# A change to a kernel

A Trainium2 kernel in raw Bass. Each change is traced through the code before it is run; then its result is given, and at the end why.

## The inputs

From the reference program:

~~~python
D_MODEL = 1024
BATCH = 1
SEQ = 1024
DEPTH = 2
GRID_W = 64
CTX_LEN = 256
MIX_WIDTH = 2 * D_MODEL
S5_WIDTH = MIX_WIDTH // 2
RG_WIDTH = MIX_WIDTH - S5_WIDTH
IN_WIDTH_EVEN = 2 * S5_WIDTH + 2 * RG_WIDTH
S5_GROUP = 16
S5_GROUPS = S5_WIDTH // S5_GROUP
S5_STATE = 64
S5_CHUNK = 128
RG_HEADS = 4
RG_HEAD_DIM = RG_WIDTH // RG_HEADS
RG_C = 8.0
CONV_W = 4
ML_WIDTH = MIX_WIDTH
IN_WIDTH_ODD = 2 * ML_WIDTH
ML_HEADS = 4
ML_HEAD_DIM = ML_WIDTH // ML_HEADS
ML_QKV_BLOCK = 4
ML_CHUNK = 64
EPS = 1e-6
kernel_name = 'hybrid_s5_rglru_mlstm_prefix_dit'
~~~

The reference program's inputs, by name, type and shape:

~~~text
x: float32 [1, 1024, 1024]
c: float32 [1, 1024]
ctx: float32 [1, 256, 1024]
c_ctx: float32 [1024]
norm_g: float32 [2, 1024]
mod_w: float32 [2, 1024, 3072]
mod_b: float32 [2, 3072]
final_g: float32 [1024]
e_w_in: float32 [1, 1024, 4096]
e_w_out: float32 [1, 2048, 1024]
s5_a_re: float32 [1, 2, 64, 64]
s5_a_im: float32 [1, 2, 64, 64]
s5_log_dt: float32 [1, 2, 64]
s5_b_re: float32 [1, 2, 64, 64, 16]
s5_b_im: float32 [1, 2, 64, 64, 16]
s5_c_re: float32 [1, 2, 64, 16, 64]
s5_c_im: float32 [1, 2, 64, 16, 64]
s5_d: float32 [1, 1024]
s5_glu_w: float32 [1, 1024, 1024]
s5_glu_b: float32 [1, 1024]
rg_conv_w: float32 [1, 4, 1024]
rg_conv_b: float32 [1, 1024]
rg_wa: float32 [1, 2, 4, 256, 256]
rg_ba: float32 [1, 2, 1024]
rg_wx: float32 [1, 2, 4, 256, 256]
rg_bx: float32 [1, 2, 1024]
rg_lam: float32 [1, 2, 1024]
o_w_in: float32 [1, 1024, 4096]
o_w_out: float32 [1, 2048, 1024]
ml_conv_w: float32 [1, 4, 2048]
ml_conv_b: float32 [1, 2048]
ml_wq: float32 [1, 512, 4, 4]
ml_wk: float32 [1, 512, 4, 4]
ml_wv: float32 [1, 512, 4, 4]
ml_w_if: float32 [1, 2, 3, 2048, 8]
ml_b_if: float32 [1, 2, 8]
ml_norm_g: float32 [1, 2048]
ml_skip: float32 [1, 2048]
~~~

## The kernel

This version passes the check below. Parts that the changes do not touch are left out, as marked.

~~~python
import math
from contextlib import ExitStack
import concourse.bass as bass
import concourse.mybir as mybir
F32 = mybir.dt.float32
F32R = mybir.dt.float32r
ALU = mybir.AluOpType
ACT = mybir.ActivationFunctionType
AX = mybir.AxisListType
P = 128
BANK = 512
D = 1024
DT = D // P
CTX, LAT = 256, 1024
TOK = CTX + LAT
# ... lines 16 to 19 left out
G, ST, HC = 64, 64, 16
T = 8
NJ = TOK // T
NJC = CTX // T
GB = 4
NB = G // GB
SL = T + 2
LAG = 2 * T - 1
PARTS = [(0, 0), (0, 1), (1, 0)]
RH, RD = 4, 256
# ... lines 30 to 59 left out
MID_SIGNALS = {"h_low": ("diag0", 1), "diag_ready": ("h_low", DT), "u_wh": ("mod0_in0", 16), "scale_row0": ("mod0_in1", 16), "u_wl": ("mod_cols", 1), "u_wd": ("sq_sum", DT - 1), "u_last": ("u_wd", 2),
    "h_back": ("mod_row", 5), "h_back2": ("par_ready", 2), "scale_row": ("scale0", 1), "sq_total": ("u_last", DT), "sq_added": ("h_back", 5), "ss_mm1": ("u_wl", DT - 2),
    "xcv_stored0": ("mod0_in2", 16), "z_stored0": ("mod0_in3", 16), "z_stored1": ("mod0_in4", 16),
    "gs_w0": ("u_w0", 64), "gs_w1": ("u_w1", 64), "glu_g0": ("rows_in", 16 * 15), "glu_g1": ("x_in", 16 * 5), "y_high": ("par_t", 3),
    "y_low": ("csig", 1), "ao_high": ("h_back2", 3), "ao_low": ("s5_nat", 1), "bo_high": ("s5_at", 1), "bo_low": ("s5_bct", 4),
    "glu_wh": ("s5_bt", 16), "glu_wl": ("s5_ct", 16), "eo_wh": ("s5_dt", 1), "eo_wl": ("s5_dar", 1), "xt_in0": ("s5_mag", 1),
# ... lines 66 to 72 stand in the diff
    "bn": ("u_stored0", 64), "rs": ("u_stored1", 64),
    "mod1_row": ("scan", 4 * NJ + 1), "mod1_cols": ("scan_v", 4 * NJ + 1), "cs_wide": ("al_ready", 1),
    "gsel_zero": ("mod1_row", 2), "gsel_ready": ("bi_zero", 1), "gquad_ready": ("cs_wide", 2), "gates_spread": ("mod1_cols", 1)}
def build(nc, A, out):
    with ExitStack() as ctx:
# ... lines 78 to 85 left out
        def sem(name):
            name = lineage(name)[0]
            if name not in sems:
                sems[name] = ctx.enter_context(nc.semaphore(name))
            return sems[name]
        def past(name, n):
            return sem(name), n + lineage(name)[1]
# ... lines 93 to 96 left out
        def mm(o, lhsT, rhs, k, n):
            return nc.tensor.matmul(o, lhsT, rhs, start=(k == 0), stop=(k == n - 1))
        AR0 = -(-nc.sbuf_base // 32) * 32
        AR = sb("arena", 47520)
        ps = ctx.enter_context(nc.psum_tensor("ps", [P, 8, BANK], F32))
        psf = ps[:, :, :].rearrange("p b c -> p (b c)")
        ps3 = [psf[:, 3 * s * BANK:3 * s * BANK + TOK] for s in range(2)]
        def at(o, n):
            return AR[:, o:o + n]
        HTo, XTo, WZo, YTo, RB = 0, 10240, 10240, 20480, 30848
# ... lines 107 to 121 left out
        W0 = -(-nc.sbuf_base // 32) * 32
        W = sb("weights", 2048)
# ... lines 124 to 130 stand in the diff
        MODU = [(1, k, 1024 * h, 1024) for k in range(DT) for h in range(2)]
# ... lines 132 to 137 stand in the diff
        sq0, sq_sum0 = at(RB + 8192, 2 * TOK).rearrange("p (s t) -> p s t", s=2), at(RB + 8192 + 2 * TOK, TOK)
        rsc0, diag0 = at(RB + 15232, NBLK), at(RB + 8192, TOK).rearrange("p (b c) -> p b c", c=P)
        ntmp = [[at(RB + 8192 + (3 + q) * TOK, TOK) for q in range(2)],
                [over(f"norm_tmp{q}", TOK, AR0 + 4 * (YTo + 5152 + q * TOK), F32)[:, :] for q in range(2)]]
# ... lines 142 to 149 left out
        y_d = dram("y_chunks", [DT, P, TOK])
        v_d = dram("s5_lags", [G, HC, LAG * HC])
        g_d = dram("s5_out_maps", [NB, P, GB * 2 * SL * HC])
        gs_d = dram("glu_gates", [DT, P, TOK])
        bo_d = dram("rg_out", [DT, P, TOK])
# ... lines 155 to 186 left out
        ew_in = A["e_w_in"][0].rearrange("(k p) (m n) -> m p k n", p=P, n=P)
        glu_v = A["s5_glu_w"][0].rearrange("(k p) (m n) -> m p k n", p=P, n=P)
        ew_out = A["e_w_out"][0].rearrange("(h k p) (m n) -> h m p k n", p=P, n=P, h=2)
        def rb(o, n):
            return at(RB + o, n)
# ... lines 192 to 210 left out
        scanP = sb("s5_scan_tmp", 256)
        SH, HG = NJ // RH, G // 2
# ... lines 213 to 222 stand in the diff
        Fg = rb(0, 2560).rearrange("p (s n) -> p s n", s=2)
        Fgv = [Fg[:, s].rearrange("p (g r k h) -> p g r k h", g=GB, r=2, h=HC) for s in range(2)]
        Mb = rb(2560, 1024).rearrange("p (s g c) -> p s g c", s=2, g=GB)
# ... lines 226 to 231 left out
        IT = rb(7692, 2 * TOK).rearrange("p (s t) -> p s t", s=2)
        AT = rb(10252, 2 * TOK).rearrange("p (s t) -> p s t", s=2)
        TT = rb(12812, CV)
# ... lines 235 to 257 stand in the diff
        GWv = GW[:, :].rearrange("p (d m k n) -> p d m k n", d=2, m=2, k=2)
        K1 = 41088
# ... lines 260 to 428 left out
        def _(sp):
            def modulation_in(c):
                c0, n = MODC[c]
                sp.dma_start(modw[c], mod_v[0][:, :, c0:c0 + n]).then_inc(sem(f"mod0_in{c}"), 16)
# ... lines 433 to 438 left out
            for s in range(2):
                sp.dma_start(Wv[:, s], ew_in[s:s + 1].rearrange("m p k n -> p (m k) n")).then_inc(sem(f"u_w{s}"), 16)
            sp.wait_ge(*past("xt_ready", 24))
            sp.dma_start(xt_d, at(XTo, DT * TOK)).then_inc(sem("xt_spilled"), 16)
            for m in range(2, DT):
                sp.wait_ge(*past("u_wh", m - 1))
                sp.wait_ge(*(past("u_wd", 2) if m < 4 else past("u_wl", m - 3)))
                sp.dma_start(Wv[:, m % 2], ew_in[m:m + 1].rearrange("m p k n -> p (m k) n")).then_inc(sem(f"u_w{m % 2}"), 16)
            sp.wait_ge(*past("u_mm0", 4))
            sp.wait_ge(*past("u_last", DT))
            with nc.allow_non_contiguous_dma(reason="a thousand skip coefficients"):
                sp.dma_start(dcol, A["s5_d"][0].rearrange("(g h) -> h g", h=HC)).then_inc(sem("s5_in"), 16)
            for s in range(2):
                sp.wait_ge(*past(f"u_stored{s}", 64))
# ... lines 453 to 474 stand in the diff
            def map_rows(i, z):
                for s in range(2):
# ... lines 477 to 479 left out
                    sp.dma_start(Fu[:, s], u_b[bass.ds(GB * b, GB)].rearrange("g q j -> q g j")).then_inc(sem(f"f_in{s}"), 16)
                    for g in range(GB):
                        sp.dma_start(Mb[:, s, g], m_d[bass.ds(GB * b + g, 1)]).then_inc(sem(f"f_in{s}"), 16)
            for s in range(2):
# ... lines 484 to 490 stand in the diff
            with sp.Fori(0, NB // 4 - 1) as i:
# ... lines 492 to 508 stand in the diff
            with sp.Fori(1, DT // 2) as i:
                for s in range(2):
                    sp.wait_ge(*past("glu_wl", 2 * i + (s - 1)))
                    sp.dma_start(Wv[:, s], glu_v[bass.ds(2 * i + s, 1)].rearrange("m p k n -> p (m k) n")).then_inc(sem(f"glu_w{s}"), 16)
                    sp.wait_ge(*past("glu_ao", 2 * i + (s - 1)))
                    sp.dma_start(GS[s], gs_d[bass.ds(2 * i + s, 1)].rearrange("o p t -> p (o t)")).then_inc(sem(f"glu_g{s}"), 16)
            def mix_weights(h, i):
                for s in range(2):
                    sp.dma_start(Wv[:, s], ew_out[h, bass.ds(2 * i + s, 1)].rearrange("m p k n -> p (m k) n")).then_inc(sem(f"eo_w{s}"), 16)
# ... lines 518 to 522 left out
                sp.dma_start(XT[:, 4 * q:4 * q + 4], xt_d.rearrange("p (k t) -> p k t", k=DT)[:, 4 * q:4 * q + 4]).then_inc(sem(f"xt_in{q}"), 16)
# ... lines 524 to 530 stand in the diff
                        sp.wait_ge(*past("eo_wl", 2 * i + (DT * h + s - 1)))
                        sp.dma_start(Wv[:, s], ew_out[h, bass.ds(2 * i + s, 1)].rearrange("m p k n -> p (m k) n")).then_inc(sem(f"eo_w{s}"), 16)
            def input_weight(i, s):
                sp.wait_ge(*past(f"xz_split{s}", i))
                sp.dma_start(Wv[:, s], ow_in[bass.ds(2 * i + s, 1)].rearrange("m p k n -> p (m k) n")).then_inc(sem(f"xz_w{s}"), 16)
            sp.wait_ge(*past("eo_wl", MT))
            for s in range(2):
                sp.dma_start(Wv[:, s], ow_in[s]).then_inc(sem(f"xz_w{s}"), 16)
# ... lines 539 to 660 left out
        def _(pe):
# ... lines 662 to 727 left out
            for m in range(2, DT):
                i, s = m // 2, m % 2
                pe.wait_ge(*past("u_wl", m - 1))
# ... lines 731 to 748 left out
            with pe.Fori(0, NB // 2) as i:
                for s in range(2):
# ... lines 751 to 753 left out
                    for r in range(2):
                        for g in range(GB):
                            if r == 1 and g == GB - 1:
                                pe.wait_ge(*past(f"g_ready{s}", i + 1))
                                pe.wait_ge(*past("v_mid", b + 1))
                                pe.wait_ge(*past("v_ev", b))
# ... lines 760 to 770 left out
                    pe.wait_ge(*past(f"ub_in{s}", 16 * i + 16))
                    pe.wait_ge(*past("wz_a", b))
# ... lines 773 to 789 stand in the diff
                pe.wait_ge(*past("rg_gw", 64 * i + 64))
                pe.wait_ge(*past("xc_ready", 2 * i + 2))
                for u in range(4):
                    d, s = u // 2, u % 2
                    for m in range(2):
                        pe.wait_ge(*past(f"rg_ev{m}", 6 * i + (2 + u)))
                        for t0, n in SEGS:
# ... lines 797 to 804 stand in the diff
                    pe.wait_ge(*past(f"gs_w{z}", 16 * i + 16))
                    pe.wait_ge(*past(f"gs_ev{j}", 2 * i + z))
                    for k in range(DT):
                        last = mm(ps[:, 4 + j, 0:n], Wv[:, z, k], HT[:, k, t0:t0 + n], k, DT)
# ... lines 809 to 815 stand in the diff
                pe.wait_ge(*past(f"y_ev{s}", 2 * i + z))
                for g in range(GB):
                    o = ps[:, 2 * s + g // 2, NJ * (g % 2):NJ * (g % 2) + NJ]
                    mm(o, Mb[:, s, g], Fu[:, s, g], 0, 3)
                    for r in range(2):
                        last = mm(o, Fgv[s][:, g, r, 1:1 + T, :].rearrange("p k h -> p (k h)"), Zb[:, s, r, g], 1 + r, 3)
                last.then_inc(sem(f"f_mm{s}"), 1)
            def modulation_unit(n):
# ... lines 824 to 833 left out
                last.then_inc(sem(f"mod1_mm{n % 3}"), 1)
            def modulation_columns():
                quads = ident[:, :].rearrange("p (g c) -> p g c", g=MQ)[:, :, 0:2]
                for z, x, c, n in ((0, 0, 0, 4), (0, MN, 16, 4), (1, 0, 32, 4), (1, MN, 64, 3)):
                    for t in range(2):
                        o = ps[:, 7, c:c + 4 * n].rearrange("p (g t w) -> p g t w", t=2, w=2)[:, :, t]
# ... lines 840 to 846 stand in the diff
                        gate_rows(i + z, 1 - z, ((0, 2), (1,))[s])
                        outputs(i, z, s)
            for z in range(2):
                for s in range(2):
# ... lines 851 to 857 stand in the diff
                        last = mm(o[:, t0:t0 + w], wp[:, a, k], xs[b][:, k, t0:t0 + w], 3 * k + q, 3 * n)
# ... lines 859 to 861 left out
            for j in range(3):
                pe.wait_ge(*past(f"gs_ev{j}", DT))
            with pe.Fori(0, DT // 2) as i:
                for s in range(2):
                    pe.wait_ge(*past("glu_wl", 2 * i + (s + 1)))
                    pe.wait_ge(*past(f"glu_sz{s}", i))
# ... lines 868 to 885 left out
            def mix(h, i, s):
                xs, low = ((AOs, "ao_low"), (BOs, "bo_low"))[h]
                pe.wait_ge(*past("eo_wl", 2 * i + (DT * h + s + 1)))
                pe.wait_ge(*past(f"eo_ev{s}", 2 * i + DT * h))
                for k in range(DT):
# ... lines 891 to 900 stand in the diff
            for h in range(2):
                with pe.Fori(1 - h, DT // 2) as i:
# ... lines 903 to 1151 left out
        def _(act):
# ... lines 1153 to 1167 left out
                    nc.scalar.activation(rsc0, ps[:, 6, 0:NBLK], ACT.Sqrt, bias=cols[:, 0:1], scale=1.0 / D).then_inc(sem("rms0"), 1)
# ... lines 1169 to 1250 left out
            def state_inputs(i, s):
# ... lines 1252 to 1258 left out
                    last.then_inc(sem(("wz_a", "wz_v")[r]), 1)
                act.wait_ge(*past("v_ev", b + 1))
                act.dma_start(v_d[bass.ds(GB * b, GB)].rearrange("g h c -> h g c"),
                              Vs.rearrange("p g i h -> p g (i h)")).then_inc(sem("v_stored"), 16)
# ... lines 1263 to 1276 left out
            with act.Fori(0, RH) as i:
                act.wait_ge(*past("rg_bo", 2 * i))
                for s in range(2):
                    act.wait_ge(*past(f"rg_pmm{s}", 2 * i + 1))
                    nc.scalar.activation(xrp[:, s, 1:1 + CTX], ps3[s][:, 0:CTX], ACT.Copy)
                    nc.scalar.activation(xrp[:, s, LOFF + 1:LOFF + 1 + LAT], ps3[s][:, CTX:TOK], ACT.Copy).then_inc(sem(f"rg_ev{s}"), 1)
                act.wait_ge(*past("xc_ready", 2 * i + 2))
                for s in range(2):
                    act.wait_ge(*past(f"rg_pmm{s}", 2 * i + 2))
# ... lines 1286 to 1289 left out
                for u in range(4):
# ... lines 1291 to 1293 left out
                    for m, (dst, c0) in enumerate(((RT, C_BA), (IT, C_BX))):
                        act.wait_ge(*past(f"rg_gmm{m}", 4 * i + (u + 1)))
# ... lines 1296 to 1298 left out
                    act.wait_ge(*past("rg_ev0", 6 * i + (3 + u)))
                    nc.scalar.activation(AT[:, s], RT[:, s], ACT.Exp, scale=lamc[:, bass.ds(2 * i + (8 * d + s), 1)]).then_inc(sem("rg_at"), 1)
                    act.wait_ge(*past("rg_at", 12 * i + (3 * u + 1)))
                    if u:
                        act.wait_ge(*past("rg_om", 4 * i + u))
# ... lines 1304 to 1327 stand in the diff
            def modulation_taken(z):
# ... lines 1329 to 1335 stand in the diff
                        gate_rows(i + z, 1 - z, ((0, 2), (1,))[s])
                        outputs(i, z, s)
            modulation_taken(0)
            for z in range(2):
# ... lines 1340 to 1352 stand in the diff
            act.wait_ge(*past("bi_zero", 1))
            def mixer_weights(t):
# ... lines 1355 to 1359 left out
                    act.dma_start(WIF[t - 3][:, :, d], A["ml_w_if"][0, d, t - 3].rearrange("(t p) n -> p t n", p=P)).then_inc(sem("ml_in"), 16)
                if t == 3:
# ... lines 1362 to 1372 stand in the diff
            def glu_gates(i, s):
                t = 2 * i + s
                act.wait_ge(*past(f"glu_g{s}", 16 * i + 16))
                nc.scalar.activation(AF32[:, bass.ds(t, 1)].rearrange("p k t -> p (k t)"), GS[s], ACT.Sigmoid).then_inc(sem("glu_sg"), 1)
# ... lines 1377 to 1413 stand in the diff
                                     X2[:, bass.ds(2 * i + s, 1)].rearrange("p k t -> p (k t)"), ACT.Square).then_inc(sem("sq_ready1"), 1)
            act.wait_ge(*past("eo_mm0", 1))
            mix_weight_high(1, 0)
# ... lines 1417 to 1453 left out
            nc.scalar.activation(xmp[:, 0, LOFF + 1:LOFF + 1 + LAT], ps3[0][:, CTX:TOK], ACT.Copy).then_inc(sem("xm_ev"), 1)
            act.wait_ge(*past("xz_mm1", 1))
            nc.scalar.activation(xmp[:, 1, 1:1 + CTX], psP[1][0], ACT.Copy)
            nc.scalar.activation(xmp[:, 1, LOFF + 1:LOFF + 1 + LAT], psL[1], ACT.Copy).then_inc(sem("xm_ev"), 1)
# ... lines 1458 to 1467 left out
            def high(o, x, name, scale=1.0):
                nc.scalar.activation(o, x, ACT.Copy, scale=scale).then_inc(sem(name), 1)
# ... lines 1470 to 1624 left out
        def _(dve):
# ... lines 1626 to 1798 left out
            def state_maps(i, s):
# ... lines 1800 to 1810 left out
                V.tensor_tensor(xo(Xw[s][1]), pw(PWE[:, :, 1]), bb(BB[:, 0]), ALU.mult).then_inc(sem(f"x_ready{s}"), 1)
            def lag_matrices(i, s, n):
# ... lines 1813 to 1815 left out
                dve.wait_ge(*past("v_stored", 16 * b))
                bank = [ps[0:HC, 6 + d].rearrange("p (g k h) -> p g k h", g=GB, h=HC) for d in range(2)]
                V.tensor_copy(Vs[:, :, 0:T], bank[1])
                V.tensor_copy(Vs[:, :, T:LAG], bank[0][:, :, 1:T])
                V.tensor_tensor(vtmp, bank[1][:, :, T - 1], Dg[:, gs], ALU.add).then_inc(sem("dve_chain"), 1)
# ... lines 1821 to 1826 stand in the diff
                V.tensor_tensor(HT[:, k], HTs[0][:, k].bitcast(F32), HLOW[:, k].bitcast(F32), ALU.add).then_inc(sem("h_back"), 1)
# ... lines 1828 to 1841 left out
            dve.wait_ge(*past("e_mm0", NB // 2))
            dve.wait_ge(*past("e_mm1", NB // 2))
            dve.wait_ge(*past("wz_a", NB))
            dve.wait_ge(*past("wz_v", NB))
            dve.wait_ge(*past("lam_ready", 1))
            V.memset(WZ[:, 0, :, HG:G], 0.0).then_inc(sem("scan_v"), 1)
# ... lines 1848 to 1850 left out
            with dve.Fori(0, RH) as i:
# ... lines 1852 to 1868 left out
                dve.wait_ge(*past("rg_bo", 2 * i))
# ... lines 1870 to 1898 left out
                def recurrence(u):
                    d, s = u // 2, u % 2
                    dve.wait_ge(*past("rg_sq", 4 * i + (u + 1)))
                    if u == 0:
                        dve.wait_ge(*past("bo_stored", 16 * i))
                    ilink(V.tensor_tensor(IT[:, s], IT[:, s], RT[:, s], ALU.mult))
                    if d == 0:
                        V.tensor_tensor_scan(HH[:, s], AT[:, s], IT[:, s], 0.0, ALU.mult, ALU.add).then_inc(sem("rg_dir"), 1)
                    else:
# ... lines 1908 to 1911 left out
                        V.tensor_tensor(HH[:, s], HH[:, s], RT[:, s], ALU.add).then_inc(sem("rg_dir"), 1)
                        dve.wait_ge(*past("rg_dir", 4 * i + (3 + s)))
                        V.tensor_tensor(HH[:, s], HH[:, s], SG[:, s], ALU.mult).then_inc(sem("rg_bo"), 1)
# ... lines 1915 to 1919 left out
            dve.wait_ge(*past("rg_bo", 2 * RH))
            dve.wait_ge(*past("scan", 4 * NJ + 1))
            dve.wait_ge(*past("scan_v", 4 * NJ + 1))
            with dve.Fori(0, NB // 2) as i:
                for s in range(2):
# ... lines 1925 to 1930 left out
                    V.tensor_copy(Zb[bk, s, :, :, NJC:NJ][:, :, :, ::-1], take(bk, slice(NJC, NJ))).then_inc(sem(f"z_ready{s}"), 1)
            def low(o, x, h, name):
                V.tensor_tensor(o, x, h.bitcast(F32), ALU.subtract).then_inc(sem(name), 1)
            def weight_low(kind, s, t):
                dve.wait_ge(*past(f"{kind}_wh", t + 1))
                low(WPs[s][:, 1], Wv[:, s], WPs[s][:, 0], f"{kind}_wl")
            def glu_mixed(i, s):
                t = 2 * i + s
                dve.wait_ge(*past("glu_sg", t + 1))
                ao = AF32[:, bass.ds(t, 1)]
                V.tensor_tensor(GS[s], GS[s], ao.rearrange("p k t -> p (k t)"), ALU.mult).then_inc(sem("glu_ev"), 1)
                dve.wait_ge(*past(f"glu_sz{s}", i + 1))
                V.tensor_tensor(SZ, SZ, YF32[:, bass.ds(t, 1)].rearrange("p k t -> p (k t)"), ALU.mult).then_inc(sem("glu_ev"), 1)
# ... lines 1944 to 1965 stand in the diff
                if h == 0:
# ... lines 1967 to 1978 left out
            def folded(t, z, n):
                dve.wait_ge(*past("fold_mm", t + 1))
                dve.wait_ge(*past(f"cq_stored{z}", 16 * n))
                V.tensor_copy(cqs[:, z], ps[:, 7, P:2 * P])
# ... lines 1983 to 1989 stand in the diff
            folded(0, 0, 0)
            weight_low("eo", 1, 3)
            with dve.Fori(1, DT // 2 - 1) as i:
# ... lines 1993 to 2125 left out
            def low(o, x, h, name):
                V.tensor_tensor(o, x, h.bitcast(F32), ALU.subtract).then_inc(sem(name), 1)
# ... lines 2128 to 2180 left out
            def head(i, last_head):
                k_ = [0]
                first = isinstance(i, int) and i == 0
# ... lines 2184 to 2318 left out
        def _(pool):
# ... lines 2320 to 2326 left out
            for m in range(2, DT):
                pool.wait_ge(*past("u_wh", m + 1))
                GP.tensor_tensor(wu[m][:, 1], Wv[:, m % 2], wu[m][:, 0].bitcast(F32), ALU.subtract).then_inc(sem("u_wl"), 1)
            for k in (1, 3, 5):
                pool.wait_ge(*past("u_last", k + 1))
                GP.tensor_tensor(HT[:, k], HTs[0][:, k].bitcast(F32), HLOW[:, k].bitcast(F32), ALU.add).then_inc(sem("h_back2"), 1)
# ... lines 2333 to 2353 left out
            pool.wait_ge(*past("wz_a", NB))
            pool.wait_ge(*past("wz_v", NB))
# ... lines 2356 to 2359 left out
            with pool.Fori(0, NJ) as i:
# ... lines 2361 to 2365 left out
                pool.wait_ge(*past("scan", 4 * i + 3))
                GP.tensor_tensor(s1, s1, s2, ALU.add).then_inc(sem("scan"), 1)
# ... lines 2368 to 2387 stand in the diff
            GP.memset(bmask, 1.0).then_inc(sem("bm"), 1)
# ... lines 2389 to 2425 left out
            def input_weight(i, s):
# ... lines 2427 to 2429 left out
                GP.tensor_tensor(WXs[s][:, 0], Wv[:, s], ones[:, :].unsqueeze(1).to_broadcast([P, DT, P]), ALU.mult).then_inc(sem("w_high"), 1)
# ... lines 2431 to 2530 left out
def kernel(**inputs):
# ... lines 2532 to 2536 left out
    arrays, A = {}, {}
    for name, a in inputs.items():
        a = np.ascontiguousarray(a)
        arrays[f"in_{name}"] = a
        A[name] = nc.dram_tensor(f"in_{name}", a.shape, _mybir.dt.from_np(a.dtype), kind="ExternalInput").ap()
# ... lines 2542 to 2544 left out
~~~

## The check

Each version is built for the chip and then run in the instruction-level simulator with its race detector on. The run must end, and the outputs must be finite and agree with the reference within bounds. A version can fail by a data race, a semaphore race, a deadlock, NaN or inf, wrong values, a read of memory that it has not written, or a refusal by the build. The simulator fills memory that was never written with NaN and refuses most reads of bytes that still belong to an earlier tile. The race detector takes semaphore waits and drains, with what follows from them, as order. Queue order serves between TensorE's matmuls and transposes, except in the row-tile case below; on another engine it does not order a compute instruction's write after an earlier compute instruction's read, whatever the distance. It also counts as data races, when nothing orders them, two engines on one PSUM bank and 32-partition quadrant, reads included; two matmuls from different row tiles of one tiling mode into one bank and quadrant; and two Pool instructions in which different Q7 cores both read or both write the same 16 partitions, the cores being counted from each operand's start partition. A wait on an engine's compute instruction covers its earlier compute instructions. Most reads of SBUF or PSUM bytes last written under another tensor's name are refused, padding included.

## Change 1, to the kernel above

~~~diff
--- before.py
+++ after.py
@@ -66,7 +66,7 @@
     "xt_in1": ("s5_ang", 1), "gs_mm0": ("s5_sin", 1), "gs_mm1": ("lam_abs", 1), "gs_ev0": ("lam_exp", 1), "gs_ev1": ("lam_ready", 1),
     "gs_ev2": ("u_mm0", 4), "gs_stored0": ("u_mm1", 3), "gs_stored1": ("u_ev0", 4), "glu_sz1": ("u_ev1", 4),
     "y_in0": ("consts", 4), "y_in1": ("sq_ready0", DT), "y_in2": ("nt_ready0", 2 * DT), "y_in3": ("rms0", 1),
-    "bo_in0": ("y_in0", 16), "bo_in1": ("y_in1", 16), "bo_in2": ("y_in2", 16), "bo_in3": ("y_in3", 16),
+    "bo_in0": ("y_in0", 16), "bo_in1": ("y_in1", 16), "bo_in2": ("y_in2", 16), "bo_in3": ("y_in3", 32),
     "wo_in3": ("rg_dir", 4 * RH), "wo_gated": ("rg_bo", 2 * RH), "wo_high": ("rg_at", 12 * RH), "wo_low": ("rg_om", 4 * RH), "mb_in0": ("rg_sq", 4 * RH),
     "mb_in1": ("rg_sg", 2 * RH), "mb_high": ("rg_gw", 64 * RH), "mb_low": ("eg_ready", 2 * NB), "xb2_in0": ("v_ev", NB), "xb2_in1": ("v_mid", NB),
     "grow_in": ("s5_tables", 1), "fin_mm": ("pool_g", NB), "fin_sq": ("s5_in", 128), "fin_rms": ("xt_spilled", 16), "fin_y": ("xc_ready", 2 * RH),
@@ -124,7 +124,7 @@
         Wv = W[:, :].rearrange("p (s k n) -> p s k n", s=2, k=DT)
         GW0 = -(-nc.sbuf_base // 32) * 32
         GW = sb("weights2", 2048)
-        modw1 = [GW[:, 0:1024], GW[:, 1024:2048], at(42112, 1024)]
+        modw1 = [at(o, 1024) for o in (44928, 45952, 42112)]
         mod1_rows = [at(43136 + 512 * z, 512) for z in range(2)]
         csw = at(44160, DT * 32).rearrange("p (k c) -> p k c", k=DT)
         MQ, MN = 4, 256
@@ -132,6 +132,7 @@
         for k in range(DT):
             MODU += [(1, k, 2048, 1024), (0, k, 2304, 768)]
         MU1 = 2 * DT
+        MODN = [2] * (NB // 2) + [3] * 5 + [1, 0, 0]
         def over(name, n, offset, dtype=F32R):
             return nc.alloc_sbuf_tensor_at(name, [P, n], dtype, offset=offset)
         squares = at(XTo, DT * TOK).rearrange("p (s t) -> p s t", s=DT)
@@ -213,10 +214,10 @@
         SPs = [[scanP[:, 128 * h + 64 * v:128 * h + 64 * v + 64].rearrange("p (r g) -> p r g", r=2) for v in range(2)] for h in range(2)]
         nat = rb(14336, 1280).rearrange("p (v q) -> p v q", q=64)
         Eg = rb(15616, 1024).rearrange("p (r g c) -> p r g c", r=2, g=GB)
-        Ub = GW[:, 0:1280].rearrange("p (s g j) -> p s g j", s=2, g=GB)
-        Vs = W[0:HC, 0:GB * LAG * HC].rearrange("p (g i h) -> p g i h", g=GB, h=HC)
-        Dg = W[0:HC, 960:960 + G * HC].rearrange("p (g h) -> p g h", h=HC)
-        dcol = W[0:HC, 1984:1984 + G]
+        Ub = [W[:, o:o + 640].rearrange("p (g j) -> p g j", g=GB) for o in (0, 1408)]
+        Vs = GW[0:HC, 0:GB * LAG * HC].rearrange("p (g i h) -> p g i h", g=GB, h=HC)
+        Dg = GW[0:HC, 960:960 + G * HC].rearrange("p (g h) -> p g h", h=HC)
+        dcol = GW[0:HC, 1984:1984 + G]
         u_b = u_d.rearrange("k (g h) (s j) -> (k g) (h s) j", h=HC, s=T)
         y_b = y_d.rearrange("k (g h) (t j) -> (k g) t h j", h=HC, t=T)
         u_stage = at(XTo, 2 * TOK).rearrange("p (z s j) -> p z s j", z=2, s=T)
@@ -235,23 +236,24 @@
         HH = rb(14095, 2 * TOK).rearrange("p (s t) -> p s t", s=2)
         SG = rb(0, 2 * TOK).rearrange("p (s t) -> p s t", s=2)
         lt = scanP[:, 0:96].rearrange("p (v c) -> p v c", v=6)
-        BBs = GW[:, 1280:1536]
+        BBs = W[:, 640:896]
         BBv = BBs.rearrange("p (s r h g) -> p s r h g", s=2, r=2, h=HC)
         sa = at(XTo + 4608, 384).rearrange("p (v r g) -> p v r g", v=3, r=2)
         tB = at(XTo + 2560, 2048).rearrange("p (r h g) -> p r h g", r=2, h=HC)
         pg1 = rb(3840, 640)
         nident = rb(11264, P)
-        Xw = [[rb(4480, 512), GW[:, 1536:2048]], [rb(4992, 512), rb(3328, 512)]]
+        Xw = [[rb(4480, 512), W[:, 896:1408]], [rb(4992, 512), rb(3328, 512)]]
         AO = rb(0, DT * TOK).rearrange("p (k t) -> p k t", k=DT)
         YT = at(YTo, DT * TOK).rearrange("p (k t) -> p k t", k=DT)
+        gst0 = GW[:, 0:TOK]
         gst = rb(8704, 2 * TOK).rearrange("p (s t) -> p s t", s=2)
         SZ, *GS = [over(f"glu_tmp{q}", TOK, AR0 + 4 * (RB + 10240 + q * TOK), F32)[:, :] for q in range(3)]
         def parts(name, offsets):
             return [over(f"{name}_part{q}", DT * TOK, AR0 + 4 * o)[:, :].rearrange("p (k t) -> p k t", k=DT) for q, o in enumerate(offsets)]
-        YTs = parts("y", (HTo, XTo))
+        YTs = parts("y", (XTo, YTo))
         AOs = parts("ao", (HTo, RB))
         BOs = parts("bo", (HTo, YTo))
-        YF32, AF32 = [over(f"{n}_full", DT * TOK, AR0 + 4 * o, F32)[:, :].rearrange("p (k t) -> p k t", k=DT) for n, o in (("y", YTo), ("ao", RB))]
+        YF32, AF32, BF32 = [over(f"{n}_full", DT * TOK, AR0 + 4 * o, F32)[:, :].rearrange("p (k t) -> p k t", k=DT) for n, o in (("y", HTo), ("ao", RB), ("bo", YTo))]
         WPs = [over(f"out_weight_parts{z}", 2048, o)[:, :].rearrange("p (q k n) -> p q k n", q=2, k=DT) for z, o in enumerate((GW0, AR0 + 4 * 44928))]
         m_d = bass.AP(v_d.tensor, 0, [[HC * LAG * HC, G], [LAG * HC, HC], [HC, T], [1, P]])
         vtmp = rb(11392, GB * HC)[0:HC].rearrange("p (g h) -> p g h", g=GB)
@@ -453,22 +455,27 @@
             with sp.Fori(0, NB // 2) as i:
                 for s in range(2):
                     sp.wait_ge(*past(f"e_mm{s}", i))
-                    sp.dma_start(Ub[:, s], u_b[bass.ds(GB * (2 * i + s), GB)].rearrange("g q j -> q g j")).then_inc(sem(f"ub_in{s}"), 16)
-            sp.wait_ge(*past("v_stored", 16 * NB))
-            sp.wait_ge(*past("e_mm0", NB // 2))
-            sp.wait_ge(*past("e_mm1", NB // 2))
-            with sp.Fori(0, RH) as i:
-                for s in range(2):
-                    sp.wait_ge(*past(f"rg_pmm{s}", 2 * i))
-                    sp.dma_start(Wv[:, s], ew_in[bass.ds(2 * i + 16 + s, 1)].rearrange("m p k n -> p (m k) n")).then_inc(sem(f"rg_w{s}"), 16)
+                    sp.dma_start(Ub[s], u_b[bass.ds(GB * (2 * i + s), GB)].rearrange("g q j -> q g j")).then_inc(sem(f"ub_in{s}"), 16)
+            def branch_out(i):
+                sp.wait_ge(*past("rg_bo", 2 * i + 2))
+                sp.dma_start(bo_d[2 * i:2 * i + 2].rearrange("s p t -> p s t"), HH).then_inc(sem("bo_stored"), 16)
+            sp.wait_ge(*past("v_mm1", NB // 2))
+            for i in range(RH):
+                for s in range(2):
+                    sp.wait_ge(*(past(f"rg_pmm{s}", 2 * i) if i else past(f"e_mm{s}", NB // 2)))
+                    sp.dma_start(Wv[:, s], ew_in[2 * i + 16 + s:2 * i + 17 + s].rearrange("m p k n -> p (m k) n")).then_inc(sem(f"rg_w{s}"), 16)
+                if i:
+                    branch_out(i - 1)
+                else:
+                    sp.wait_ge(*past("v_stored", 16 * NB))
                 for s in range(2):
                     sp.wait_ge(*past(f"rg_gmm{s}", 4 * i))
                 for d in range(2):
                     for m, name in enumerate(("rg_wa", "rg_wx")):
-                        sp.dma_start(GWv[:, d, m], A[name][0, d, bass.ds(i, 1)].rearrange("o (k p) n -> p (o k) n", p=P)).then_inc(sem("rg_gw"), 16)
+                        sp.dma_start(GWv[:, d, m], A[name][0, d, i:i + 1].rearrange("o (k p) n -> p (o k) n", p=P)).then_inc(sem("rg_gw"), 16)
                 for s in range(2):
                     sp.wait_ge(*past(f"rg_pmm{s}", 2 * i + 1))
-                    sp.dma_start(Wv[:, s], ew_in[bass.ds(2 * i + 24 + s, 1)].rearrange("m p k n -> p (m k) n")).then_inc(sem(f"rg_w{s}"), 16)
+                    sp.dma_start(Wv[:, s], ew_in[2 * i + 24 + s:2 * i + 25 + s].rearrange("m p k n -> p (m k) n")).then_inc(sem(f"rg_w{s}"), 16)
             def gate_weight(i, z):
                 sp.wait_ge(*past(f"gs_mm{z}", 3 * i))
                 sp.dma_start(Wv[:, z], ew_in[bass.ds(2 * i + 8 + z, 1)].rearrange("m p k n -> p (m k) n")).then_inc(sem(f"gs_w{z}"), 16)
@@ -484,7 +491,7 @@
                 sp.wait_ge(*past(f"rg_pmm{s}", 2 * RH))
             for z in range(2):
                 gate_weight(0, z)
-            sp.wait_ge(*past("rg_bo", 2 * RH))
+            branch_out(RH - 1)
             sp.wait_ge(*past("g_stored0", 16 * NB // 2))
             sp.wait_ge(*past("g_stored1", 16 * NB // 2))
             map_rows(0, 0)
@@ -492,17 +499,20 @@
                 for z in range(2):
                     gate_weight(i + 1, z)
                     map_rows(i + z, 1 - z)
+            def glu_weight(s):
+                sp.wait_ge(*past(f"gs_mm{s}", 12))
+                sp.dma_start(Wv[:, s], glu_v[s]).then_inc(sem(f"glu_w{s}"), 16)
+            glu_weight(0)
             map_rows(NB // 4 - 1, 1)
-            for z in range(2):
-                sp.wait_ge(*past(f"gs_mm{z}", 12))
-            for s in range(2):
-                sp.wait_ge(*past(f"z_ready{s}", NB // 2))
+            sp.wait_ge(*past("gs_mm1", 12))
+            for q, (k0, n) in enumerate(((0, 2), (2, 2), (4, 2), (6, 1), (7, 1))):
+                for s in range(2):
+                    sp.wait_ge(*past(f"y_stored{s}", 16 * GB * (k0 + n)))
+                sp.dma_start(YF32[:, k0:k0 + n], y_d[k0:k0 + n].rearrange("k p t -> p k t")).then_inc(sem(f"y_in{min(q, 3)}"), 16)
+                if q == 0:
+                    glu_weight(1)
+            for s in range(2):
                 sp.wait_ge(*past(f"gs_stored{s}", 64))
-                sp.dma_start(Wv[:, s], glu_v[s]).then_inc(sem(f"glu_w{s}"), 16)
-            for q in range(4):
-                for s in range(2):
-                    sp.wait_ge(*past(f"y_stored{s}", 16 * GB * 2 * (q + 1)))
-                sp.dma_start(YF32[:, 2 * q:2 * q + 2], y_d[2 * q:2 * q + 2].rearrange("k p t -> p k t")).then_inc(sem(f"y_in{q}"), 16)
             sp.wait_ge(*past("mod1_cols", 1))
             for s in range(2):
                 sp.dma_start(GS[s], gs_d[s]).then_inc(sem(f"glu_g{s}"), 16)
@@ -524,7 +534,7 @@
             sp.wait_ge(*past("glu_ao", DT))
             sp.wait_ge(*past("bo_stored", 16 * RH))
             for q in range(4):
-                sp.dma_start(YF32[:, 2 * q:2 * q + 2], bo_d[2 * q:2 * q + 2].rearrange("k p t -> p k t")).then_inc(sem(f"bo_in{q}"), 16)
+                sp.dma_start(BF32[:, 2 * q:2 * q + 2], bo_d[2 * q:2 * q + 2].rearrange("k p t -> p k t")).then_inc(sem(f"bo_in{q}"), 16)
             for h in range(2):
                 with sp.Fori(1 - h, DT // 2) as i:
                     for s in range(2):
@@ -773,17 +783,20 @@
                     pe.wait_ge(*past("wz_v", b))
                     for r in range(2):
                         for g in range(GB):
-                            last = mm(ps[:, 2 + 2 * r + g // 2, NJ * (g % 2):NJ * (g % 2) + NJ], Eg[:, r, g], Ub[:, s, g], 0, 1)
+                            last = mm(ps[:, 2 + 2 * r + g // 2, NJ * (g % 2):NJ * (g % 2) + NJ], Eg[:, r, g], Ub[s][:, g], 0, 1)
                     last.then_inc(sem(f"e_mm{s}"), 1)
-            pe.wait_ge(*past("wz_a", NB))
-            pe.wait_ge(*past("wz_v", NB))
-            pe.wait_ge(*past("v_ev", NB))
-            with pe.Fori(0, RH) as i:
+            pe.wait_ge(*past("h_back", 5))
+            pe.wait_ge(*past("h_back2", 3))
+            def branch_head(i):
                 for kind in range(2):
                     for s in range(2):
                         pe.wait_ge(*past(f"rg_w{s}", 32 * i + 16 * kind + 16))
                         pe.wait_ge(*past(f"rg_ev{s}", 6 * i + kind))
                         for t0, n in SEGS:
+                            if isinstance(i, int) and kind == 0 and s == 0 and t0 == 1024:
+                                pe.wait_ge(*past("wz_a", NB))
+                                pe.wait_ge(*past("wz_v", NB))
+                                pe.wait_ge(*past("v_ev", NB))
                             for k in range(DT):
                                 last = mm(ps3[s][:, t0:t0 + n], Wv[:, s, k], HT[:, k, t0:t0 + n], k, DT)
                         last.then_inc(sem(f"rg_pmm{s}"), 1)
@@ -797,8 +810,9 @@
                             for k in range(2):
                                 last = mm(ps3[m][:, t0:t0 + n], GWv[:, d, m, k, P * s:P * s + P], xcb[:, k, t0:t0 + n], k, 2)
                         last.then_inc(sem(f"rg_gmm{m}"), 1)
-            pe.wait_ge(*past("rg_ev0", 6 * RH))
-            pe.wait_ge(*past("rg_ev1", 6 * RH))
+            branch_head(0)
+            with pe.Fori(1, RH) as i:
+                branch_head(i)
             def gate_rows(i, z, js):
                 for j in js:
                     t0, n = SEGS[j]
@@ -809,7 +823,7 @@
                     last.then_inc(sem(f"gs_mm{z}"), 1)
             def outputs(i, z, s):
                 b = 4 * i + 2 * z + s
-                for n in (2 * b, 2 * b + 1):
+                for n in range(sum(MODN[:b]), sum(MODN[:b + 1])):
                     modulation_unit(n)
                 pe.wait_ge(*past(f"f_in{s}", 192 * i + (96 * z + 96)))
                 pe.wait_ge(*past(f"z_ready{s}", 2 * i + (z + 1)))
@@ -840,7 +854,10 @@
                         pe.wait_ge(*past("mod1_row", 2))
                         last = mm(o, mod1_rows[z][:, x + P * t:x + P * t + P], quads[:, 0:n], 0, 1)
                 last.then_inc(sem("mod1_cols"), 1)
-            gate_rows(0, 0, (0, 2, 1))
+            gate_rows(0, 0, (2,))
+            pe.wait_ge(*past("rg_ev0", 6 * RH))
+            pe.wait_ge(*past("rg_ev1", 6 * RH))
+            gate_rows(0, 0, (0, 1))
             for i in range(NB // 4 - 1):
                 for z in range(2):
                     for s in range(2):
@@ -851,7 +868,8 @@
                     if z == 0:
                         gate_rows(NB // 4 - 1, 1, ((0, 2), (1,))[s])
                     outputs(NB // 4 - 1, z, s)
-            modulation_columns()
+                    if z and not s:
+                        modulation_columns()
             def three_parts(o, wp, xs, k, n):
                 for q, (a, b) in enumerate(PARTS):
                     for t0, w in SEGS:
@@ -891,10 +909,10 @@
                     pe.wait_ge(*past(low, k + 1))
                     last = three_parts(ps3[s], WPs[s], xs, k, DT)
                 last.then_inc(sem(f"eo_mm{s}"), 1)
-            for s in range(2):
-                pe.wait_ge(*past(f"glu_sz{s}", 4))
+            pe.wait_ge(*past("glu_sz0", 4))
             mix(0, 0, 0)
             fold_transposes(0)
+            pe.wait_ge(*past("glu_sz1", 4))
             mix(0, 0, 1)
             pe.wait_ge(*past("eo_ev0", 2))
             fold_sums(0)
@@ -1304,24 +1322,26 @@
                     nc.scalar.activation(TT[:, 0:TOK], AT[:, s], ACT.Square).then_inc(sem("rg_at"), 1)
                     nc.scalar.activation(RT[:, s], RT[:, s], ACT.Tanh, scale=lamc[:, bass.ds(2 * i + (16 + 8 * d + s), 1)]).then_inc(sem("rg_at"), 1)
                 root(3)
-                act.wait_ge(*past("rg_bo", 2 * i + 2))
-                act.dma_start(bo_d[bass.ds(2 * i, 2)].rearrange("s p t -> p s t"), HH).then_inc(sem("bo_stored"), 16)
             def gate_rows(i, z, js):
                 if 0 in js:
                     act.wait_ge(*past(f"gs_stored{z}", 16 * i))
+                first = isinstance(i, int) and i == 0 and z == 0
+                o = gst0 if first else gst[:, z]
                 for j in js:
                     t0, n = SEGS[j]
-                    act.wait_ge(*past(f"gs_mm{z}", 3 * i + ((0, 2, 1).index(j) + 1)))
-                    nc.scalar.activation(gst[:, z, t0:t0 + n], ps[:, 4 + j, 0:n], ACT.Copy).then_inc(sem(f"gs_ev{j}"), 1)
+                    act.wait_ge(*past(f"gs_mm{z}", 3 * i + ((2, 0, 1) if first else (0, 2, 1)).index(j) + 1))
+                    nc.scalar.activation(o[:, t0:t0 + n], ps[:, 4 + j, 0:n], ACT.Copy).then_inc(sem(f"gs_ev{j}"), 1)
                 if 1 in js:
                     for j in range(3):
                         act.wait_ge(*past(f"gs_ev{j}", 2 * i + (z + 1)))
-                    act.dma_start(gs_d[bass.ds(2 * i + z, 1)].rearrange("o p t -> p (o t)"), gst[:, z]).then_inc(sem(f"gs_stored{z}"), 16)
-            def outputs(i, z, s):
+                    act.dma_start(gs_d[bass.ds(2 * i + z, 1)].rearrange("o p t -> p (o t)"), o).then_inc(sem(f"gs_stored{z}"), 16)
+            def outputs(i, z, s, then=None):
                 act.wait_ge(*past(f"f_mm{s}", 2 * i + (z + 1)))
                 act.wait_ge(*past(f"y_stored{s}", 2 * 16 * GB * i + 16 * GB * z))
                 nc.scalar.activation(Yb[:, s].rearrange("p (a b) j -> p a (b j)", a=2),
                                      ps[:, 2 * s:2 * s + 2, 0:2 * NJ], ACT.Gelu_apprx_tanh).then_inc(sem(f"y_ev{s}"), 1)
+                if then:
+                    then()
                 act.wait_ge(*past(f"y_ev{s}", 2 * i + (z + 1)))
                 for g in range(GB):
                     act.dma_start(y_b[bass.ds(GB * (4 * i + 2 * z + s) + g, 1)].rearrange("o t h j -> (o t) h j"), Yb[:, s, g]).then_inc(sem(f"y_stored{s}"), 16)
@@ -1329,7 +1349,8 @@
                 for q in range(3):
                     act.wait_ge(*past(f"mod1_mm{q}", (MU1 * (z + 1) - q + 2) // 3))
                 nc.scalar.activation(mod1_rows[z], ps[:, 7], ACT.Copy).then_inc(sem("mod1_row"), 1)
-            gate_rows(0, 0, (0, 2, 1))
+            gate_rows(0, 0, (2, 0, 1))
+            act.wait_ge(*past("rg_bo", 2 * RH))
             with act.Fori(0, 2) as i:
                 for z in range(2):
                     for s in range(2):
@@ -1340,13 +1361,32 @@
                 for s in range(2):
                     gate_rows(2 + z, 1 - z, ((0, 2), (1,))[s])
                     outputs(2, z, s)
-            for z in range(2):
-                for s in range(2):
-                    if z == 0:
-                        gate_rows(NB // 4 - 1, 1, ((0, 2), (1,))[s])
-                    if z and s:
-                        modulation_taken(1)
-                    outputs(NB // 4 - 1, z, s)
+            def high(o, x, name):
+                nc.scalar.activation(o, x, ACT.Copy).then_inc(sem(name), 1)
+            def glu_weight_high(i, s):
+                act.wait_ge(*past(f"glu_w{s}", 16 * i + 16))
+                high(WPs[s][:, 0], Wv[:, s], "glu_wh")
+            def outputs_high(k):
+                act.wait_ge(*past(f"y_in{min(k // 2, 3)}", 32 if k == DT - 1 else 16))
+                high(YTs[0][:, k], YF32[:, k], "y_high")
+            for s in range(2):
+                gate_rows(NB // 4 - 1, 1, ((0, 2), (1,))[s])
+                if s:
+                    modulation_taken(1)
+                outputs(NB // 4 - 1, 0, s)
+            act.wait_ge(*past("gs_stored0", 16))
+            glu_weight_high(0, 0)
+            for s in range(2):
+                act.wait_ge(*past(f"z_ready{s}", NB // 2))
+            outputs(NB // 4 - 1, 1, 0, lambda: outputs_high(0))
+            outputs_high(1)
+            outputs(NB // 4 - 1, 1, 1)
+            outputs_high(2)
+            for z in range(3):
+                act.wait_ge(*past(f"mod1_mm{z}", (11, 11, 10)[z]))
+            glu_weight_high(0, 1)
+            for k in range(3, DT):
+                outputs_high(k)
             act.wait_ge(*past("bo_stored", 16 * RH))
             act.wait_ge(*past("scan", 4 * NJ + 1))
             act.wait_ge(*past("scan_v", 4 * NJ + 1))
@@ -1362,11 +1402,6 @@
                     for d in range(2):
                         for n in range(2):
                             act.dma_start(BI[64 * n + 32 * d:64 * n + 32 * d + MH, :], A["ml_b_if"][0, d, MH * n:MH * n + MH].rearrange("(h o) -> h o", o=1)).then_inc(sem("ml_in"), 16)
-            def high(o, x, name):
-                nc.scalar.activation(o, x, ACT.Copy).then_inc(sem(name), 1)
-            def glu_weight_high(i, s):
-                act.wait_ge(*past(f"glu_w{s}", 16 * i + 16))
-                high(WPs[s][:, 0], Wv[:, s], "glu_wh")
             def mix_weight_high(i, s):
                 act.wait_ge(*past(f"eo_w{s}", 16 * i + 16))
                 high(WPs[s][:, 0], Wv[:, s], "eo_wh")
@@ -1377,37 +1412,31 @@
                 act.wait_ge(*past(f"glu_mm{s}", i + 1))
                 act.wait_ge(*past("glu_ao", t))
                 nc.scalar.activation(SZ, ps3[s], ACT.Sigmoid, bias=PV[:, bass.ds(t + C_GLUB, 1)]).then_inc(sem(f"glu_sz{s}"), 1)
-            for z in range(2):
-                act.wait_ge(*past(f"gs_mm{z}", 12))
-            for k in range(DT):
-                act.wait_ge(*past(f"y_in{k // 2}", 16))
-                high(YTs[0][:, k], YF32[:, k], "y_high")
-                if k == 0:
-                    for z in range(2):
-                        act.wait_ge(*past(f"mod1_mm{z}", 11))
-                    glu_weight_high(0, 0)
             for s in range(2):
                 act.wait_ge(*past(f"gs_stored{s}", 64))
                 act.wait_ge(*past(f"y_stored{s}", 16 * GB * (NB // 2)))
-            act.wait_ge(*past("mod1_mm2", 10))
-            glu_weight_high(0, 1)
             for i in range(DT // 2 - 1):
                 for s in range(2):
                     glu_gates(i, s)
                     glu_weight_high(i + 1, s)
                     mixer_weights(2 * i + s)
-            for s in range(2):
-                glu_gates(DT // 2 - 1, s)
-                mix_weight_high(0, s)
-            for k in range(DT):
+            def mixed_high(k):
                 act.wait_ge(*past("glu_ao", k + 1))
                 high(AOs[0][:, k], AF32[:, k], "ao_high")
+            glu_gates(DT // 2 - 1, 0)
+            mix_weight_high(0, 0)
+            for k in range(DT - 2):
+                mixed_high(k)
+            glu_gates(DT // 2 - 1, 1)
+            mix_weight_high(0, 1)
+            for k in (DT - 2, DT - 1):
+                mixed_high(k)
             def transposed(u):
                 act.wait_ge(*past("bd_t", u + 1))
                 nc.scalar.activation(BDT.rearrange("p m c -> p (m c)"), ps[:, 6, 0:3 * P], ACT.Copy).then_inc(sem("bdt_ready"), 1)
             def bo_high(k):
                 act.wait_ge(*past(f"bo_in{k // 2}", 16))
-                high(BOs[0][:, k], YF32[:, k], "bo_high")
+                high(BOs[0][:, k], BF32[:, k], "bo_high")
             def square_mixed(i, s):
                 act.wait_ge(*past(f"eo_ev{s}", 2 * i + (DT + 2)))
                 nc.scalar.activation(squares[:, bass.ds(2 * i + s, 1)].rearrange("p k t -> p (k t)"),
@@ -1821,6 +1850,7 @@
                 chained(n)
                 V.tensor_tensor(Vs[:, :, T - 1], bank[0][:, :, 0], vtmp, ALU.add).then_inc(sem("v_ev"), 1)
             dve.wait_ge(*past("u_mm0", 4))
+            dve.wait_ge(*past("u_wl", DT - 2))
             state_maps(0, 0)
             for k in (0, 2, 4, 6, 7):
                 dve.wait_ge(*past("u_last", k + 1))
@@ -1944,22 +1974,27 @@
                 dve.wait_ge(*past("glu_ev", 4 * i + (2 * s + 2)))
                 V.tensor_tensor(ao.rearrange("p k (j t) -> p (k j) t", t=T), SZ.rearrange("p (t j) -> p j t", t=T),
                                 GS[s].rearrange("p (j t) -> p j t", t=T), ALU.mult).then_inc(sem("glu_ao"), 1)
+            weight_low("glu", 0, 0)
             for k in range(DT):
                 dve.wait_ge(*past("y_high", k + 1))
                 low(YTs[1][:, k], YF32[:, k], YTs[0][:, k], "y_low")
-                if k == 0:
-                    weight_low("glu", 0, 0)
-            weight_low("glu", 1, 1)
+                if k == 2:
+                    weight_low("glu", 1, 1)
             with dve.Fori(0, DT // 2 - 1) as i:
                 for s in range(2):
                     glu_mixed(i, s)
                     weight_low("glu", s, 2 * i + (s + 2))
-            for s in range(2):
-                glu_mixed(DT // 2 - 1, s)
-                weight_low("eo", s, s)
-            for k in range(DT):
+            def mixed_low(k):
                 dve.wait_ge(*past("ao_high", k + 1))
                 low(AOs[1][:, k], AF32[:, k], AOs[0][:, k], "ao_low")
+            glu_mixed(DT // 2 - 1, 0)
+            weight_low("eo", 0, 0)
+            for k in range(DT - 2):
+                mixed_low(k)
+            glu_mixed(DT // 2 - 1, 1)
+            mixed_low(DT - 2)
+            weight_low("eo", 1, 1)
+            mixed_low(DT - 1)
             modulation(1)
             def mixed_in(h, i, s):
                 dve.wait_ge(*past(f"eo_mm{s}", i + (DT // 2 * h + 1)))
@@ -1983,7 +2018,7 @@
                 V.tensor_copy(WFc[:, bass.ds(t, 1)].rearrange("p t w n -> p (t w n)"), ps[:, 7, 0:32]).then_inc(sem("fold_ev"), 1)
             def bo_low(k):
                 dve.wait_ge(*past("bo_high", k + 1))
-                low(BOs[1][:, k], YF32[:, k], BOs[0][:, k], "bo_low")
+                low(BOs[1][:, k], BF32[:, k], BOs[0][:, k], "bo_low")
             mixed_in(0, 0, 0)
             weight_low("eo", 0, 2)
             mixed_in(0, 0, 1)
@@ -2368,20 +2403,18 @@
                 pool.wait_ge(*past("scan", 4 * i + 4))
                 GP.tensor_tensor(w, w, s1, ALU.add).then_inc(sem("scan"), 1)
             GP.memset(BI[:, :], 0.0).then_inc(sem("bi_zero"), 1)
-            for m in range(2):
-                pool.wait_ge(*past(f"rg_gmm{m}", 4 * RH))
             def modulation_in(n):
                 l, k, c0, w = MODU[n]
                 if n >= 3:
                     pool.wait_ge(*past(f"mod1_mm{n % 3}", n // 3))
                 pool.dma_start(modw1[n % 3][:, 0:w], mod_k[l][k][:, c0:c0 + w]).then_inc(sem(f"mod1_in{n % 3}"), 16)
-            modulation_in(0)
-            modulation_in(1)
             pool.wait_ge(*past("rg_bo", 2 * RH))
-            modulation_in(2)
             GP.memset(at(44160, DT * 32), 0.0).then_inc(sem("cs_wide"), 1)
             pool.wait_ge(*past("cs_wide", 1))
             GP.tensor_copy(csw[:, :, 0:2], csv).then_inc(sem("cs_wide"), 1)
+            pool.wait_ge(*past("bo_stored", 16 * RH))
+            for n in range(3):
+                modulation_in(n)
             for n in range(3, len(MODU)):
                 modulation_in(n)
             pool.wait_ge(*past("glu_ao", DT))
~~~

### Trace

1. Hunks in order.
- Lineage: `bo_in3` starts 32 above `y_in3`.
- `modw1` moves to arena 44928, 45952, 42112; `MODN` is added.
- `Ub`, `BBs` and `Xw[0][1]` move into `W`; `Vs`, `Dg` and `dcol` move into `GW`.
- `gst0` is `GW[:, 0:1280]`; `YTs` goes to XTo/YTo, `YF32` to HTo, `BF32` to YTo.
- SP: the branch loop is unrolled with `branch_out`; the GLU weights come earlier; the y loads are five DMAs on four semaphores.
- PE: `branch_head(0)` is peeled, `gate_rows(0,0)` reordered, units follow `MODN`, columns move.
- ACT: `gst0`, early `glu_weight_high`, interleaved `outputs_high`, `mixed_high`.
- DVE: an added `u_wl` wait, reordered lows, `BF32`. Pool: `modulation_in` now follows `bo_stored`.

2. `MODN`: eight 2s, five 3s, then 1, 0, 0 make 16+15+1 = 32 over 16 entries, and `MODU` has 16+16 = 32. By n % 3 the counts are 11, 11, 10, matching ACT's `(11, 11, 10)[z]`. PE issues unit 31 at b=13. ACT's `modulation_taken(1)` precedes `outputs(3, 0, 1)`, which is b=13, and PE issues that unit before the b=13 matmuls. `modulation_columns` at b=14 then waits on `mod1_row` 2, which ACT can give. No cycle here.

3. Does `modw1` hit live data? `HH` is RB+14095 = 44943 up to 47503, so slots 44928 and 45952 overlap it. Pool waits on `bo_stored` 16*RH, so the last store from `HH` has landed. Slot 42112 lies in `AT` (41100 to 43660), dead after `rg_bo`. The slots end at 46976, inside the 47520 arena. `gst` ends at RB+11264 = 42112, exactly below slot 2. The offsets of `Fu`, `Zb` and `Yb` are left out.

4. `W`/`GW` swap. `state_maps(0, 0)` writes `W[:, 896:1408]`. Pool may still read `Wv` for `u_wl`; the added `dve.wait_ge(*past("u_wl", DT - 2))` closes that. `rg_w0` overwrites columns 0 to 1024 (`Ub[0]`, `BBs`, part of `Xw`) after `v_mm1` 8 and `e_mm0` 8; `rg_w1` waits on `e_mm1` 8 for `Ub[1]`, columns 1408 to 2048. `rg_gw` overwrites `Vs` only after `v_stored` 16*NB. The writers of `BBs` are left out.

5. `branch_head(0)` starts before the last `wz` evacuations. `ps3[0]` is banks 0 to 2 and `e_mm` wrote banks 2 to 5. The segment at t0 = 1024 lands in bank 2, and its waits on `wz_a`, `wz_v` and `v_ev` come first; `ps3[1]` is issued afterwards. Who last read banks 0 and 1 is left out. `HT` is covered by `h_back` 5 and `h_back2` 3. `gate_rows(0, 0, (2,))` uses bank 6, outside `ps3`, and the `rg_ev` waits precede banks 4 and 5.

6. Gate order: PE increments `gs_mm0` for j = 2, 0, 1, and ACT waits with `(2, 0, 1).index(j) + 1` = 1, 2, 3. The counts agree. `gst0` overwrites gate weights whose matmuls precede `gs_mm0` in PE order, and matmuls complete in that order. `glu_weight_high(0, 0)` writes `GW[:, 0:1024]` after `gs_stored0` 16, so the store from `gst0` has read its source.

7. SP branch order: at i=1 SP waits for `rg_bo` 2 before the gate weights of head 1. Head 0 needs only weights already sent: its second pair follows at the end of trip 0. At i=3 the same holds with `rg_bo` 6. DVE's `bo_stored` 16*i wait is fed by `branch_out(i - 1)`. No cycle.

8. New y buffers. `YF32` at HTo overwrites `HT`; SP has waited on `gs_mm0` 12 and `gs_mm1` 12, the last `HT` reads. `WZ` spans 2*161*64 = 20608 columns from 10240, so `YTs` lie on it; ACT waits on `z_ready0/1` 8 before `outputs_high(0)`, and DVE's `YTs[1]` writes follow `y_high`. Later, `mixed_high(k)` for k below 6 writes HTo chunks 0 to 5 while `glu_mixed(3, 1)` reads chunk 7: disjoint. Chunks 6 and 7 wait on `glu_ao` 7 and 8. `BF32` at YTo is loaded after `glu_ao` DT, when every GLU matmul has read `YTs[1]`.

9. The y load counts. A chunk k is two blocks b, one per s, each adding 64 to `y_stored{s}`. The five DMAs need:
- q=0: 128, `y_in0`
- q=1: 256, `y_in1`
- q=2: 384, `y_in2`
- q=3: 448, `y_in3`
- q=4: 512, `y_in3`

Thus `sem(f"y_in{min(q, 3)}")` puts both single-chunk DMAs on one semaphore. The total is 32, so the lineage base of `bo_in3` is right.

10. Can both be in flight? After q=3 SP waits only for `y_stored0` and `y_stored1` at 512, then issues q=4. The last 64 of each come from ACT's `outputs(NB // 4 - 1, 1, s)`. ACT issues those stores before `outputs_high(2)`, long before any wait on `y_in3`. Neither ACT's path nor SP's makes q=4 depend on q=3's completion.

11. What waits? `outputs_high(6)` waits for `y_in3` 16, and `outputs_high(7)` for 32. The wait for 16 is meant for q=3, which writes `YF32[:, 6]`. With q=4 in flight its increments can fill that 16: all sixteen from q=4, or a mixture of the two. The Trainium skill's DMA page says completion is not FIFO per issuing engine, and that two DMAs in flight on one semaphore let the lower wait pass before the first has fully landed. The same SP queue therefore closes nothing. The other shared semaphores seen differ: `f_in{s}` is waited at the full group count, and `rg_w{s}`'s next DMA follows a matmul that waited on the previous one.

12. Consequence: the wait at 16 can be met by different increments. The `ACT.Copy` from `YF32[:, 6]` is then also unordered against the q=3 write, as a secondary data race. The semaphore condition is the direct one, since the wait's meaning is ambiguous whatever the actual timing.

13. Remaining places. `weight_low("glu", 1, 1)` after chunk 2 needs `glu_wh` 2, which ACT gives after `outputs_high(2)`: no cycle. `mix(0, 0, 0)` writes `ps3[0]` after `glu_sz0` 4, and `mix(0, 0, 1)` follows `glu_sz1` 4. `SZ` and `GS` ordering is unchanged.

14. Weighing: capacities, counts and overlays that can be checked hold. The one open fault is `y_in3`, shared by two unordered DMAs with an intermediate wait at 16. The forecast is a semaphore race report at that wait. The doubt is whether the detector treats two completions of one issuing queue as ordered.

Verdict before the run: it fails with a semaphore race (chance of passing: 33 in 100).

### Result

The version failed with a semaphore race.

~~~text
SemaphoreRace: SP (I-541) increments semaphore 146:rms0 from 17 to 33 and is not ordered after Activation (I-10465)'s wait for it >= 17, which can be met by SP (I-538) (incremented it to 17) and also by this update: on hardware the wait may pass after either.
~~~

## Trying a fix

Steps 10 and 11 found it. `y_in3` is `rms0` from 1, so SP I-538 (q=3) makes 17, SP I-541 (q=4) makes 33, and Activation I-10465 waits at 17 in `outputs_high(6)`. SP must issue q=4 after q=3's full count, keeping the early chunk-6 wait.

~~~diff
--- before.py
+++ after.py
@@ -509,4 +509,6 @@
                 for s in range(2):
                     sp.wait_ge(*past(f"y_stored{s}", 16 * GB * (k0 + n)))
+                if q == 4:
+                    sp.wait_ge(*past("y_in3", 16))
                 sp.dma_start(YF32[:, k0:k0 + n], y_d[k0:k0 + n].rearrange("k p t -> p k t")).then_inc(sem(f"y_in{min(q, 3)}"), 16)
                 if q == 0:
~~~

The increment from 17 to 33 now follows the one that the wait at 17 counts, so only q=3 can meet that wait. The totals stay 16 and 32, and `bo_in3` keeps its base. SP waits only for its own issued load, so no cycle arises. The remaining risk is a second fault behind the first, in the moved overlays or in left-out lines; the printed orders checked make a pass more likely than not. Chance of passing: 70 in 100.

The patched version passed the check.

The pass confirms that holding q=4 until `y_in3` 16 removes the reported race, with no fault behind it in the check; it was not run on a chip. This cures the fault: q=4's increments now follow those that the wait in `outputs_high(6)` counts. It gives up the overlap of the last two y loads and also holds back SP's later `GS` loads. The moved overlays passed together; no run tested a hunk alone.

## Why change 1 failed

A wait for at least a count is safe against an increment that it did not count, but that could fill the count in place of one it counted, only where that increment is ordered after the wait, or after the increments that the wait counted. Here q=4's were ordered after neither, which is the rule behind the message's "may pass after either". Before the change the four y loads had one semaphore each and each wait took the whole count of 16, so no other y load could fill it.

A chip would be exposed too. The Trainium skill's DMA page says that two DMAs in flight on one semaphore can let the lower wait pass early, with stale data seen on trn2 in one test program. Here `ACT.Copy` could read chunk 6 before it lands; that was not run on a chip.

The trace in hindsight. The forecast was right. Steps 9 to 11 decided it, and they hold. Step 3 (`Fu`, `Zb`, `Yb` offsets), step 4 (writers of `BBs`), step 5 (last readers of banks 0 and 1) and step 8 (the shape of `WZ`) rested partly on left-out lines; the patched version keeps all of these, and its pass speaks for them in the simulator. The doubt of step 14 is settled: the checker does not treat the order of these two DMAs on the SP queue as protection for this wait. The data race of step 12 was not reported.

To carry over. For each wait for at least a count, check that every increment of the semaphore that the wait does not count, but that could fill the count in place of one it counts, is ordered after the wait, or after the increments that it counts. A load split into more DMAs than it has semaphores, with a wait below the shared total, is one place to look. Issue from the same queue does not give that order.
